# Transformer blocks with several attention kinds, gating and a feed-forward layer

A Trainium2 kernel in Tile, and a series of changes to it. Each change is traced through the code, then its result is given.

The kernel runs two layers over 256 tokens, then a second block and a feed-forward part, with the residual `x` kept in SBUF. The operands of the projections and of the attention products are split into a high and a low F32R part, and `fm`, `tok` and `av_passes` add three matmul products per block in a PSUM bank. `attn1` sends attention units through `pipeline` in stages, and between stages `pump` advances the generator `proj1`, which emits the projections of the same layer except the output one. RMS statistics are squares summed in `acc`, in places with the last one left in `sq`, and reduced over partitions by a matmul with `ones`, then turned into a scale by `rstd`. Tile derives all semaphores from the tile accesses, and the `bufs` of each tag limit how many tiles of it are live.

## The inputs

The reference program's inputs, by name, type and shape:

~~~text
x: float32 [1, 256, 1024]
mem: float32 [1, 256, 1024]
norm_g: float32 [2, 1024]
w_in: float32 [2, 1024, 3584]
mem_norm_g: float32 [2, 1024]
w_mem_kv: float32 [2, 1024, 512]
w_out: float32 [2, 1024, 1024]
final_norm_g: float32 [1024]
meta_tokens_2: float32 [16, 1024]
pre_mix_gain_2: float32 [1, 1024]
w_in_2: float32 [1, 1024, 6656]
b_gate_2: float32 [1, 2048]
attn_sink_2: float32 [1, 16]
lambda_q1_2: float32 [1, 64]
lambda_k1_2: float32 [1, 64]
lambda_q2_2: float32 [1, 64]
lambda_k2_2: float32 [1, 64]
diff_subln_gain_2: float32 [1, 128]
w_branch_swa_2: float32 [1, 1024, 1024]
w_branch_diff_2: float32 [1, 1024, 1024]
w_out_2: float32 [1, 1024, 1024]
post_mix_gain_2: float32 [1, 1024]
pre_ffn_gain_2: float32 [1, 1024]
w_ffn_in_2: float32 [1, 1024, 5632]
w_ffn_out_2: float32 [1, 2816, 1024]
post_ffn_gain_2: float32 [1, 1024]
~~~

## The kernel

This version passes the check below. Parts that the changes do not touch are left out, as marked.

~~~python
import math
from contextlib import ExitStack, contextmanager
import numpy as np
import concourse.bass as bass
import concourse.tile as tile
from concourse import mybir
from concourse._compat import with_exitstack
F32 = mybir.dt.float32
F32R = mybir.dt.float32r
BF = mybir.dt.bfloat16
AF = mybir.ActivationFunctionType
ALU = mybir.AluOpType
AX = mybir.AxisListType
AHEAD = 120
R1 = 6.0
R2 = 6.0
R3 = 3.0
R4 = 12.0
R5 = 5.0
F0 = 8
F1 = 7
F2 = 8
FX = 7
EARLY = 4
TAIL = 2
P = 128
T = 256
M = 16
TM = T + M
EPS = 1e-6
NEG = -1e30
LN_EXP = "natural_log_exp_and_others"
EXP_TANH = "exp_and_others"
SILU = "silu_and_others"
LAMBDA_INIT = 0.8 - 0.6 * math.exp(-0.3 * 0)
DFF_T = 22
# ... lines 37 to 65 left out
STREAM = stream_layout()
G_NORM, G_MEM, G_FINAL, G_PREMIX, G_POSTMIX, G_PREFFN, G_POSTFFN, G_BGATE, G_SUBLN = 0, 16, 32, 40, 48, 56, 64, 72, 88
NG = 89
C_ID, C_TRI, C_MU, C_ML, C_MS = 0, 128, 256, 384, 512
C_B1 = 640
C_B2 = C_B1 + 1024
NC_ = C_B2 + 512 + 2 * TM
@with_exitstack
def kernel_body(ctx: ExitStack, tc: tile.TileContext, xT, memT, metaT, wall, gpack, lamv, sinkv, cpack, gpost, out):
    nc = tc.nc
    PE, ACT, DVE, POOL, SP = nc.tensor, nc.scalar, nc.vector, nc.gpsimd, nc.sync
    wp = ctx.enter_context(tc.tile_pool(name="wp", bufs=4))
    cp = ctx.enter_context(tc.tile_pool(name="cp", bufs=1))
    wk = ctx.enter_context(tc.tile_pool(name="wk", bufs=2))
    at = ctx.enter_context(tc.tile_pool(name="at", bufs=2))
    b1 = ExitStack()
    p1 = b1.enter_context(tc.tile_pool(name="p1", bufs=1))
    ps = ctx.enter_context(tc.tile_pool(name="ps", bufs=2, space=bass.MemoryType.PSUM))
    def table(name):
        return tc.keep_in_program_order(ACT.preload_act_table_set(name))
    def f(t):
        return t.bitcast(F32)
    @contextmanager
    def sooner(n):
        tc.cur_priority -= n
        yield
        tc.cur_priority += n
    def bank(tag):
        return ps.tile([P, 512], F32, tag=tag, name=tag, bufs=2)
    ring = [0]
    def wbank():
        ring[0] += 1
        return bank(("pj", "s", "t", "o")[ring[0] % 4])
    def mm(o, lhsT, rhs, start, stop):
        return PE.matmul(o, lhsT, rhs, start=start, stop=stop, skip_group_check=True)
# ... lines 101 to 103 left out
    def w_dma(half=None):
# ... lines 105 to 109 left out
        if i not in raw:
            raw[i] = wp.tile([P, 1024], F32, tag="raw", name="raw")
# ... lines 112 to 115 left out
    def w_split(half=None, pin=False):
        i = st["split"]
        if i >= len(STREAM):
            return
        _, _, kt, cw = STREAM[i]
        n = kt * cw
        if i not in split:
            split[i] = (wp.tile([P, 1024], F32R, tag="wh", name="wh"), wp.tile([P, 1024], F32R, tag="wl", name="wl"))
        h, l = split[i]
        c = slice(0, n) if half is None else slice(half * n // 2, (half + 1) * n // 2)
        hilo(h[:, c], l[:, c], raw[i][:, c], pin=pin)
        if half != 0:
            raw.pop(i)
            split[i] = tuple(a[:, :n].rearrange("p (k c) -> p k c", c=cw) for a in (h, l))
            st["split"] = i + 1
# ... lines 131 to 137 left out
    def ahead():
        if st["split"] < st["use"] + 3:
            w_split()
        if st["dma"] < st["split"] + 4:
            w_dma()
    def fm(o, name, idx, rh, rl, n, start=True, kts=None, late=0, lo_last=False, feed=(3, 11)):
        wh, wl = w_next(name, idx)
        kts = list(kts or range(wh.shape[1]))
        cut = len(kts) - late
        seq = [(k, w) for ks in (kts[:cut], kts[cut:]) for w in (0, 1) for k in ks] if lo_last else \
            [(k, w) for k in kts for w in (0, 1)]
        for j, (k, w) in enumerate(seq):
            if w == 0:
                mm(o, wh[:, k, :], rh[:, k, :n], start and j == 0, False)
                mm(o, wh[:, k, :], rl[:, k, :n], False, False)
            else:
                mm(o, wl[:, k, :], rh[:, k, :n], False, j == len(seq) - 1)
            if j in feed:
                ahead()
            if j % 2:
                yield
    def tok(o, name, j, xh, xl):
        for half in range(2):
            wh, wl = w_next(name, 2 * j + half)
            for k in range(4):
                kk = 4 * half + k
                for t in range(2):
                    a = half == 0 and k == 0
                    z = kk == 7
                    s = slice(t * P, (t + 1) * P)
                    ot = o[:, t * 256:(t + 1) * 256]
                    mm(ot, xh[:, kk, s], wh[:, k, :], a and t == 0, False)
                    mm(ot, xh[:, kk, s], wl[:, k, :], False, False)
                    mm(ot, xl[:, kk, s], wh[:, k, :], False, z)
                if k in (0, 2):
                    ahead()
                yield
    x = cp.tile([P, 8, T], F32, name="x")
    gp = cp.tile([P, NG], F32, name="gp")
# ... lines 177 to 183 left out
    cb = cp.tile([P, P], F32, name="cb")
    SP.dma_start(cb, cpack[:, :P])
    cm = at.tile([P, 512], F32, tag="rp2", name="cm")
    SP.dma_start(cm, cpack[:, P:640])
    w_dma()
    nsink = cp.tile([P, 16], F32, name="nsink")
    lv = wk.tile([P, T], F32, tag="ut", name="lv", bufs=1)
    mem = p1.tile([P, 8, T], F32, name="mem")
    table(LN_EXP)
    eps = cp.tile([P, 1], F32, name="eps")
    POOL.memset(eps, EPS)
    nln2 = cp.tile([P, 1], F32, name="nln2")
    POOL.memset(nln2, -math.log(2.0))
    ones = cp.tile([P, P], F32, name="ones")
    POOL.memset(ones, 1.0 / 1024.0)
    ident = cb
    identb = cp.tile([P, P], BF, name="identb")
    masks = cp.tile([P, 3, P], BF, name="masks")
    trin = cp.tile([P, 2, P], F32R, name="trin")
    def late_consts():
        DVE.tensor_copy(identb, ident)
        DVE.tensor_copy(masks.rearrange("p a b -> p (a b)"), cm[:, C_MU - P:C_MU + 384 - P])
        DVE.tensor_copy(trin[:, 0, :], cm[:, C_TRI - P:C_TRI])
        DVE.tensor_scalar(trin[:, 1, :], ident, 0.0, -1.0, op0=ALU.mult, op1=ALU.add)
    MU, ML, MS = masks[:, 0, :], masks[:, 1, :], masks[:, 2, :]
    def rstd(v, o, shape, add=EPS, pin=False):
        L = wk.tile(shape, F32, tag="rs_l", name="rs_l", bufs=1)
        y = wk.tile(shape, F32, tag="rs_y", name="rs_y", bufs=1)
        p = shape[0]
        keep = tc.keep_in_program_order if pin else (lambda i: i)
        keep(ACT.activation(L, v, AF.Ln, bias=eps[:p] if add else 0.0))
        keep(ACT.activation(y, L, AF.Exp, bias=nln2[:p], scale=-0.5))
        keep(ACT.activation(L, y, AF.Square, scale=2.0))
        DVE.scalar_tensor_tensor(L, v, add, L, op0=ALU.add, op1=ALU.mult)
        DVE.scalar_tensor_tensor(o, L, 3.0, y, op0=ALU.subtract, op1=ALU.mult, reverse0=True)
    def token_cols(r, rc):
        for j in range(2):
            d = wk.tile([P, T], F32, tag="sq", name="diag")[:, :P]
            DVE.scalar_tensor_tensor(d, r[:, j * P:(j + 1) * P], 1.0, ident, op0=ALU.mult, op1=ALU.mult,
                                     accum_out=rc[:, j:j + 1])
    def hilo(h, l, src, scale=None, pin=False, eng=DVE):
        if scale is None:
            i1 = ACT.activation(h, src, AF.Copy)
            i2 = eng.tensor_tensor(l, src, f(h), op=ALU.subtract)
        else:
            i1 = ACT.activation(h, src, AF.Copy, scale=scale)
            i2 = eng.scalar_tensor_tensor(l, src, scale, f(h), op0=ALU.mult, op1=ALU.subtract)
        if pin:
            tc.keep_in_program_order(i1)
            tc.keep_in_program_order(i2)
    def run(g):
        for _ in g:
            pass
    uh = cp.tile([P, 8, TM], F32R, name="uh")
    ul = cp.tile([P, 8, TM], F32R, name="ul")
    vth = p1.tile([P, 2, 8, 192], F32R, name="vth")
    vtl = p1.tile([P, 2, 8, 192], F32R, name="vtl")
# ... lines 241 to 243 left out
    mrs = p1.tile([P, T], F32, name="mrs")
    mrc = p1.tile([P, 2], F32, name="mrc")
    def squares(acc, sq, src, k, scale=1.0, pin=False, last=7):
        i = ACT.activation(sq if k else acc, src, AF.Square, scale=scale)
        if pin:
            tc.keep_in_program_order(i)
        if 0 < k < last:
            POOL.tensor_tensor(acc, acc, sq, op=ALU.add)
    def stat(o, *parts, start=True, pin=False):
        for n, a in enumerate(parts):
            i = mm(o, ones, a, start and n == 0, n == len(parts) - 1)
            if pin:
                tc.keep_in_program_order(i)
    def mem_split(l):
        S["mh"] = mh = p1.tile([P, 8, T], F32R, tag="mxh", name="mh")
        S["ml"] = ml = p1.tile([P, 8, T], F32R, tag="mxl", name="ml")
# ... lines 260 to 264 left out
    def meta_u():
        meta = p1.tile([P, 8, M], F32, tag="meta", name="meta")
        tc.keep_in_program_order(SP.dma_start(meta, metaT))
        macc = wk.tile([P, T], F32, tag="sq", name="macc")[:, :M]
        msq = wk.tile([P, T], F32, tag="sq2", name="msq")[:, :P].rearrange("p (a b) -> p a b", a=8)
        tc.keep_in_program_order(ACT.activation(msq, meta, AF.Square))
        DVE.tensor_reduce(macc, msq.rearrange("p k m -> p m k"), axis=AX.X, op=ALU.add)
        o = bank("s")
        mm(o[:, :M], ones, macc, True, True)
        rm = wk.tile([P, T], F32, tag="sq", name="rm")[:, :M]
        rstd(o[:, :M], rm, [P, M])
        for k in range(8):
            DVE.scalar_tensor_tensor(meta[:, k, :], meta[:, k, :], gp[:, G_PREMIX + k:G_PREMIX + k + 1], rm,
                                     op0=ALU.mult, op1=ALU.mult)
        hilo(uh[:, :, T:], ul[:, :, T:], meta)
    def mem_stats():
        acc = wk.tile([P, T], F32, tag="acc", name="acc")
        for k in range(8):
            sq = wk.tile([P, T], F32, tag="sq", name="sq")
            tc.keep_in_program_order(POOL.tensor_tensor(sq if k else acc, mem[:, k, :], mem[:, k, :], op=ALU.mult))
            if k:
                POOL.tensor_tensor(acc, acc, sq, op=ALU.add)
            yield
        o = bank("o")
        stat(o[:, :T], acc)
        rstd(o[:, :T], mrs, [P, T])
        token_cols(mrs, mrc)
    def x_split(k, g, pin=False):
        hilo(uh[:, k, :T], ul[:, k, :T], x[:, k, :], g, pin=pin)
    def rope(pt, n, C, S, hi, lo, two=False, pool=""):
        t1 = at.tile([P, 512], F32, tag="rp1", name="rp1")
        t2 = at.tile([P, 512], F32, tag="rp2", name="rp2")
        def v(t):
            return t[:, :512].rearrange("p (a b) -> p a b", a=2) if two else t[:, :n]
        def eng(c):
            return POOL if c in pool else DVE
        DVE.stream_shuffle(v(t2), v(pt), SHUF[0])
        DVE.tensor_tensor(v(t1), v(pt), C, op=ALU.mult)
        eng("s").tensor_tensor(v(t2), v(t2), S, op=ALU.mult)
        eng("a").tensor_tensor(v(t1), v(t1), v(t2), op=ALU.add)
        ACT.activation(hi, v(t1), AF.Copy)
        eng("l").tensor_tensor(lo, v(t1), f(hi), op=ALU.subtract)
    SHUF = [[i + 8 if i < 8 else i - 8 if i < 16 else i for i in range(32)]]
    def v_out(o, pair, hi_t, lo_t, scale=None):
        for t in range(2):
            src = o[:, t * 256:(t + 1) * 256].rearrange("p (a s d) -> p a s d", a=2, s=2)
            h = hi_t[:, t, pair:pair + 2, :].rearrange("p a (s d) -> p a s d", s=3)[:, :, 0:3:2, :]
            l = lo_t[:, t, pair:pair + 2, :].rearrange("p a (s d) -> p a s d", s=3)[:, :, 0:3:2, :]
            if scale is None:
                hilo(h, l, src)
            else:
                for a in range(2):
                    hilo(h[:, a], l[:, a], src[:, a], scale[:, t:t + 1])
    S = {}
    def flat(t):
        return t.rearrange("p a b -> p (a b)")
    def qk_tiles():
        return tuple(p1.tile([P, 2, T], F32R, tag="qk" + e, name="qk" + e, bufs=4) for e in "hl")
    def scaled(o, r):
        t = at.tile([P, 512], F32, tag="rp1", name="rp1")
        DVE.tensor_tensor(t.rearrange("p (a b) -> p a b", a=2), o.rearrange("p (a b) -> p a b", a=2), r, op=ALU.mult)
        return t
# ... lines 327 to 345 left out
    def proj1(l, gate, done, stats):
        crr = p1.tile([P, 4, T], F32, tag="cr1", name="cr1")
        if l:
            POOL.dma_start(flat(crr), cpack[:, C_B1:C_B1 + 1024])
        rr = p1.tile([P, 2, T], F32, tag="rr", name="rr")
        rc = p1.tile([P, 2], F32, tag="rc", name="rc")
        r = rr[:, 0, :]
        for i in range(3):
            g = qk_pair(f"sk{l}", f"sq{l}", i, i, f"s{i}", rr)
            if i == 1 and l == 0:
                tc.keep_in_program_order(SP.dma_start(flat(crr), cpack[:, C_B1:C_B1 + 1024]))
                tc.keep_in_program_order(SP.dma_start(nsink, bass.AP(tensor=sinkv.tensor, offset=sinkv.offset, ap=[[0, P], [1, 16]])))
                tc.keep_in_program_order(SP.dma_start(lv, bass.AP(tensor=lamv.tensor, offset=lamv.offset, ap=[[0, P], [1, 256]])))
                for k in range(0, 8, 4):
                    tc.keep_in_program_order(SP.dma_start(mem[:, k:k + 4, :], memT[:, k:k + 4, :]))
            if i == 0:
                for _ in range(12):
                    yield next(g)
                o = bank("o")
                stat(o[:, :T], *stats)
                rstd(o[:, :T], r, [P, T])
                DVE.tensor_scalar(rr[:, 1, :], r, 0.125, None, op0=ALU.mult)
                token_cols(r, rc)
            yield from g
        bg = mem_split(l)
        for j in range(3):
            o = bank("pj")
            for n, _ in enumerate(tok(o, f"v{l}", j, uh, ul)):
                if n % 2 == 1 or l == 0:
                    next(bg, None)
                yield
            v_out(o, 2 * j, vth, vtl, rc)
        run(bg)
        done.add("v")
        tc.keep_in_program_order(DVE.tensor_tensor(crr, crr, r[:, None, :].to_broadcast([P, 4, T]), op=ALU.mult))
        yield from mkv(l)
        yield from qk_pair(f"mq{l}", f"mq{l}", 0, 1, "mq", rr[:, 1:2, :].to_broadcast([P, 2, T]))
        done.add("mq")
        if l == 0:
            meta_u()
        for i in range(3):
            yield from qk_pair(f"bk{l}", f"bq{l}", i, i, f"b{i}", None, crr)
            done.add(f"b{i}")
        for i in range(4):
            o = bank("pj")
            yield from fm(o[:, :T], f"g{l}", 2 * i, uh, ul, T)
            yield from fm(o[:, T:], f"g{l}", 2 * i + 1, uh, ul, T, start=False)
            gi = gate[:, 2 * i:2 * i + 2, :]
            DVE.tensor_tensor(gi, o.rearrange("p (a b) -> p a b", a=2), r[:, None, :].to_broadcast([P, 2, T]),
                              op=ALU.mult)
            t = at.tile([P, 512], F32, tag="rp1", name="th1")
            ACT.activation(t, flat(gi), AF.Tanh, scale=0.5)
            DVE.scalar_tensor_tensor(flat(gi), t, 1.0, flat(gi), op0=ALU.add, op1=ALU.mult)
            done.add(f"g{i}")
        table(LN_EXP)
    class Pump:
        def __init__(self, g, done):
            self.g, self.done, self.n, self.over = g, done, 0, False
        def __call__(self, n):
# ... lines 405 to 409 left out
        def need(self, label):
            with sooner(-AHEAD):
                while label not in self.done:
                    assert not self.over, label
                    self(1)
    def pipeline(items, pump, per, stages=3):
        n = len(items)
        acc = 0.0
        for t in range(n + stages - 1):
            for s in range(stages):
                i = t - s
                if 0 <= i < n and s < len(items[i]):
                    with sooner(AHEAD):
                        items[i][s]()
                acc += per / stages
                k = int(acc)
                acc -= k
                pump(k)
    def soft_unit(score, n, tiles, dst, q0, out=None):
        c = {}
        def s0():
            o = bank("s")
            score(o)
            nm = at.tile([P, 1], F32, tag="nm", name="nm", bufs=4)
            DVE.tensor_reduce(nm, o[:, :n], axis=AX.X, op=ALU.max, negate=True)
            p = at.tile([P, TM], F32, tag="p", name="p", bufs=4)
            sm = at.tile([P, 1], F32, tag="sm", name="sm", bufs=4)
            ACT.activation(p[:, :n], o[:, :n], AF.Exp, bias=nm, accum_out=sm)
            c.update(p=p, sm=sm)
        def s1():
            p, sm = c["p"], c["sm"]
            r = at.tile([P, 1], F32, tag="r", name="r", bufs=4)
            DVE.reciprocal(r, sm)
            m = tiles * P
            ACT.activation(p[:, :m], p[:, :m], AF.Copy, scale=r)
            o = bank("t")
            for k in range(tiles):
                PE.transpose(o[:, k * P:(k + 1) * P], p[:, k * P:(k + 1) * P], ident)
            h, l = dst()
            hilo(h[:, :tiles, q0:q0 + P], l[:, :tiles, q0:q0 + P], o[:, :m].rearrange("p (k q) -> p k q", k=tiles))
        return s0, s1
    def av_passes(o, vh, vl, ph, pl, start, stop, q0=0):
        mm(o, vh, ph, start, False)
        mm(o, vh, pl, False, False)
        mm(o, vl, ph, False, stop)
    def attn1(l, pump, oall, gate, mix, late):
        PO, PH = {}, {}
        def av(pair, half, causal):
            ph, pl = PH.pop((pair, half))
            if half == 0:
                PO[pair] = bank("o")
            o = PO[pair]
            c = slice(64 * half, 64 * half + 128)
            for k in range(2):
                q0 = P if (causal and k == 1) else 0
                av_passes(o[:, q0:T], vth[:, k, pair, c], vtl[:, k, pair, c], ph[:, k, q0:T], pl[:, k, q0:T],
                          half == 0 and k == 0, half == 1 and k == 1)
            if half == 1:
                if f"g{pair // 2}" in pump.done:
                    DVE.tensor_tensor(oall[:, pair, :], o[:, :T], gate[:, pair, :], op=ALU.mult)
                    mix(pair)
                else:
                    ACT.activation(oall[:, pair, :], o[:, :T], AF.Copy)
                    late.append(pair)
        def new_p(pair, half):
            def g():
                if (pair, half) not in PH:
                    PH[pair, half] = (p1.tile([P, 2, T], F32R, tag="ph", name="ph", bufs=2),
                                      p1.tile([P, 2, T], F32R, tag="pl", name="pl", bufs=2))
                return PH[pair, half]
            return g
        def mem_unit(t, half, qt):
            r0 = 64 * half
            qh, ql = S["mq"]
            kh, kl = S["mk"]
            def score(o):
                qa, qb = qh[r0:r0 + 64, t, qt * P:(qt + 1) * P], ql[r0:r0 + 64, t, qt * P:(qt + 1) * P]
                mm(o[:, :T], qa, kh[r0:r0 + 64, t, :], True, False)
                mm(o[:, :T], qa, kl[r0:r0 + 64, t, :], False, False)
                mm(o[:, :T], qb, kh[r0:r0 + 64, t, :], False, True)
            s0, s1 = soft_unit(score, T, 2, new_p(6 + t, half), qt * P)
            return [s0, s1, (lambda: av(6 + t, half, False)) if qt else (lambda: None)]
        def mb_unit(i, half, qt):
            r0 = 64 * half
            n = (qt + 1) * P
            def score(o):
                h, l = S[f"b{i}"]
                rr = slice(r0, r0 + 64)
                qa, qb = h[rr, 1, qt * P:(qt + 1) * P], l[rr, 1, qt * P:(qt + 1) * P]
                mm(o[:, :n], qa, h[rr, 0, :n], True, False)
                mm(o[:, :n], qa, l[rr, 0, :n], False, False)
                mm(o[:, :n], qb, h[rr, 0, :n], False, False)
                mm(o[:, qt * P:n], identb, MU, False, True)
            s0, s1 = soft_unit(score, n, qt + 1, new_p(3 + i, half), qt * P)
            return [s0, s1, (lambda: av(3 + i, half, True)) if qt else (lambda: None)]
        def sb_unit(i, half):
            c = {}
            rr = slice(64 * half, 64 * half + 64)
            def s0():
                h, l = S[f"s{i}"]
                o = bank("s" if half else "t")
                for k, (c0, q0, n) in enumerate(((0, 0, T), (T, P, P))):
                    ks = slice(k * P, (k + 1) * P)
                    ot = o[:, c0:c0 + n]
                    mm(ot, h[rr, 0, ks], h[rr, 1, q0:q0 + n], k == 0, False)
                    mm(ot, h[rr, 0, ks], l[rr, 1, q0:q0 + n], False, False)
                    mm(ot, l[rr, 0, ks], h[rr, 1, q0:q0 + n], False, False)
                mm(o.rearrange("p (a b) -> p a b", a=2)[:, :, :P], identb, MS[:, None, :].to_broadcast([P, 2, P]), False, True)
                z = o[:, :384]
                e = p1.tile([P, 384], F32, bufs=2, tag="e", name="e")
                ACT.activation(e, z, AF.Abs)
                ACT.activation(e, e, AF.Exp, scale=-1.0)
                ACT.activation(e, e, AF.Ln, bias=1.0)
                DVE.scalar_tensor_tensor(e, z, 0.0, e, op0=ALU.max, op1=ALU.add)
                sh = p1.tile([P, 384], F32R, bufs=2, tag="sh", name="sh")
                sl = p1.tile([P, 384], F32R, bufs=2, tag="sl", name="sl")
                hilo(sh, sl, e)
                c.update(o=o, s=(sh, sl))
            def s1():
                o = c["o"]
                for a, s in enumerate(c["s"]):
                    mm(o[:, :384], trin[:, 0, :], s, False, False)
                    mm(o[:, P:T], trin[:, 1, :], s[:, T:384], False, a == 1)
                w = p1.tile([P, 384], F32, bufs=2, tag="e", name="w")
                ACT.activation(w, o[:, :384], AF.Exp)
                ph, pl = new_p(i, half)()
                for k, (c0, q0, n) in enumerate(((0, 0, T), (T, P, P))):
                    hilo(ph[:, k, q0:q0 + n], pl[:, k, q0:q0 + n], w[:, c0:c0 + n])
            return [s0, s1, lambda: av(i, half, True)]
        pump.need("v")
        pipeline([sb_unit(i, h) for i in range(3) for h in range(2)], pump, R1)
        pump.need("mq")
        items = [mem_unit(t, h, q) for t in range(2) for h in range(2) for q in range(2)]
        pipeline(items, pump, R2)
        for i in range(3):
            pump.need(f"b{i}")
        pipeline([mb_unit(i, h, q) for i in range(3) for h in range(2) for q in range(2)], pump, R3)
        pump(10 ** 6)
    r1 = cp.tile([P, T], F32, name="r1")
    r2 = cp.tile([P, T], F32, name="r2")
    gfp = cp.tile([P, 8], F32, name="gfp")
    DVE.tensor_tensor(gfp, gp[:, G_FINAL:G_FINAL + 8], gp[:, G_PREMIX:G_PREMIX + 8], op=ALU.mult)
    acc = wk.tile([P, T], F32, tag="acc", name="acc")
    for k in range(8):
        x_split(k, gp[:, G_NORM + k:G_NORM + k + 1], pin=True)
        if k in (1, 3):
            w_split(k // 2, pin=True)
    w_split(0, pin=True)
    w_split(1, pin=True)
    for k in range(8):
        sq = wk.tile([P, T], F32, tag="sq", name="sq")
        squares(acc, sq, x[:, k, :], k, pin=True, last=FX)
    late_consts()
    for l in range(2):
        gate = p1.tile([P, 8, T], F32, tag="ga", name="gate")
        oall = p1.tile([P, 8, T], F32, tag="oa", name="oall")
        done = set()
        pump = Pump(proj1(l, gate, done, (acc, sq) if (F0 if l else FX) == 7 else (acc,)), done)
        order = [0, 1, 2, 6, 7, 3, 4, 5]
        X = []
        late = []
        def mix(k):
            if not X:
                X.extend(p1.tile([P, 8, T], F32R, tag=e, name=e) for e in ("mxh", "mxl"))
            hilo(X[0][:, k, :], X[1][:, k, :], oall[:, k, :], 0.5)
        attn1(l, pump, oall, gate, mix, late)
        for k in late:
            DVE.tensor_tensor(oall[:, k, :], oall[:, k, :], gate[:, k, :], op=ALU.mult)
            mix(k)
        xh, xl = X
        acc = wk.tile([P, T], F32, tag="acc", name="acc")
        if l == 1:
            acc2 = wk.tile([P, T], F32, tag="acc", name="acc2")
        for k in range(8):
            o = wbank()
            run(fm(o[:, :T], f"o{l}", k, xh, xl, T, kts=order, lo_last=k >= 3))
            DVE.tensor_tensor(x[:, k, :], o[:, :T], x[:, k, :], op=ALU.add)
            x_split(k, gp[:, G_NORM + 8 + k:G_NORM + 9 + k] if l == 0 else gfp[:, k:k + 1])
            sq = wk.tile([P, T], F32, tag="sq", name="sq")
            squares(acc, sq, x[:, k, :], k, last=F1 if l else F0)
            if l == 1:
                sq2 = wk.tile([P, T], F32, tag="sq2", name="sq2")
                squares(acc2, sq2, x[:, k, :], k, scale=gp[:, G_FINAL + k:G_FINAL + k + 1], last=F1)
    b1.close()
    b2 = ExitStack()
    p2 = b2.enter_context(tc.tile_pool(name="p2", bufs=1, reuse_waits="tile"))
    cr2 = p2.tile([P, 512 + 2 * TM], F32, name="cr2")
    ACT.dma_start(cr2, cpack[:, C_B2:])
    hb = cp.tile([P, 16], F32, name="hb")
    DVE.tensor_scalar(hb, gp[:, G_BGATE:G_BGATE + 16], 0.5, None, op0=ALU.mult)
    gsub = cp.tile([P, 1], F32, name="gsub")
    DVE.tensor_scalar(gsub, gp[:, G_SUBLN:G_SUBLN + 1], 1.0 - LAMBDA_INIT, None, op0=ALU.mult)
    nlam = cp.tile([P, 1], F32, name="nlam")
    lt = wk.tile([P, T], F32, tag="sq", name="lt")[:, :P].rearrange("p (a b) -> p a b", a=2)
    lvv = lv.rearrange("p (a b c) -> p a b c", a=2, b=2)
    DVE.tensor_tensor(lt, lvv[:, :, 0, :], lvv[:, :, 1, :], op=ALU.mult)
    ls = p2.tile([P, 2], F32, tag="ls", name="ls", bufs=1)
    DVE.tensor_reduce(ls, lt, axis=AX.X, op=ALU.add)
    ACT.activation(ls, ls, AF.Exp)
    DVE.tensor_tensor(nlam, ls[:, 1:2], ls[:, 0:1], op=ALU.subtract)
    DVE.tensor_scalar(nlam, nlam, -LAMBDA_INIT, None, op0=ALU.add)
    DVE.tensor_scalar(nsink, nsink, -1.0, None, op0=ALU.mult)
    ones128 = p2.tile([P, P], F32, name="ones128")
    POOL.memset(ones128, 1.0 / 128.0)
    rc2 = cp.tile([P, 2], F32, name="rc2")
    wmask = p2.tile([P, 2 * T - 96], BF, name="wmask")
    POOL.memset(wmask, 0.0)
    POOL.tensor_copy(wmask[:, T + M:T + M + P], MU)
    POOL.tensor_copy(wmask[:, :P], ML)
    wmask = (wmask[:, P + M:P + M + TM], wmask[:, :TM])
    def norms2():
        o = bank("s")
        stat(o[:, :T], *((acc, sq) if F1 == 7 else (acc,)))
        stat(o[:, T:], *((acc2, sq2) if F1 == 7 else (acc2,)), start=False)
        t = wk.tile([P, T], F32, tag="ut", name="ut", bufs=1)
        DVE.tensor_scalar(t, o[:, :T], EPS, EPS * EPS, op0=ALU.mult, op1=ALU.add)
        DVE.tensor_tensor(t, t, o[:, T:], op=ALU.add)
        rstd(t, r2, [P, T], 0.0)
        token_cols(r2, rc2)
        DVE.tensor_tensor(cr2[:, :512].rearrange("p (a b) -> p a b", a=2), cr2[:, :512].rearrange("p (a b) -> p a b", a=2),
                          r2[:, None, :].to_broadcast([P, 2, T]), op=ALU.mult)
        c = cr2[:, 512:].rearrange("p (a b) -> p a b", a=2)[:, :, :T]
        DVE.tensor_tensor(c, c, r2[:, None, :].to_broadcast([P, 2, T]), op=ALU.mult)
        rstd(o[:, :T], r1, [P, T])
    SHUF[0] = [i ^ 16 for i in range(32)]
    Cq, Sq, Ck, Sk = cr2[:, :T], cr2[:, T:512], cr2[:, 512:512 + TM], cr2[:, 512 + TM:]
    odh = p2.tile([P, 8, T], F32R, name="odh", tag="odh")
    odl = p2.tile([P, 8, T], F32R, name="odl", tag="odl")
    osh = p2.tile([P, 8, T], F32R, name="osh", tag="osh")
    osl = p2.tile([P, 8, T], F32R, name="osl", tag="osl")
    mg = p2.tile([P, 8, T], F32, name="mg")
    ga = p2.tile([P, 8, T], F32, name="ga")
    vah = p2.tile([P, 2, T], F32R, name="vah")
    val = p2.tile([P, 2, T], F32R, name="val")
    vam = p2.tile([P, T], F32R, name="vam")
    VM = [p2.tile([P, T], F32R, name=f"vm{i}") for i in range(2)]
    PM = [p2.tile([P, 512], F32R, name=f"pm{i}") for i in range(2)]
    for t in [vam] + VM + PM:
        POOL.memset(f(t), 0.0)
    def v_chunk(name, j, vm, hi, lo):
        vt = at.tile([P, 2, TM], F32, tag="vt", name="vt", bufs=1)
# ... lines 651 to 664 left out
        for t in range(2):
            hilo(hi[:, t, :], lo[:, t, :], o[:, t * T:(t + 1) * T], rc2[:, t:t + 1])
        ACT.activation(vm[0:M, :], em[:M, :T], AF.Copy)
        ACT.activation(vm[64:64 + M, :], em[:M, :T], AF.Copy)
        DVE.tensor_tensor(vm[32:48, :], em[:M, :T], f(vm)[0:M, :], op=ALU.subtract)
        yield
    D = {}
    def k_tile(name, i, tag, bufs):
        o = bank("o" if (name, i) == ("kb", 1) else "pj")
        yield from fm(o[:, :TM], name, i, uh, ul, TM)
        h = p2.tile([P, TM], F32R, tag=tag + "h", name=tag + "h", bufs=bufs)
        l = p2.tile([P, TM], F32R, tag=tag + "l", name=tag + "l", bufs=bufs)
        rope(o, TM, Ck, Sk, h, l, pool="sl" if (name, i) == ("kb", 0) else "s" if name == "kb" else "")
        D[tag, i] = (h, l)
    done = set()
    def wait(label):
        while label is not None and label not in done:
            yield
    def proj2(done):
        for j in range(4):
            yield from wait(f"A{j - 2}" if j >= 2 else None)
            hi = p2.tile([P, 2, T], F32R, tag="vbh", name="vbh", bufs=2)
            lo = p2.tile([P, 2, T], F32R, tag="vbl", name="vbl", bufs=2)
            yield from v_chunk("vb", j, VM[j % 2], hi, lo)
            D["vb", j] = (hi, lo)
            for h_ in (2 * j, 2 * j + 1):
                yield from k_tile("kb", h_, "kb", 3)
                o = bank("o" if h_ == 0 else "t" if h_ == 1 else "pj")
                yield from fm(o[:, :T], "qb", h_, uh, ul, T)
                h = p2.tile([P, T], F32R, tag="qbh", name="qbh", bufs=3)
                l = p2.tile([P, T], F32R, tag="qbl", name="qbl", bufs=3)
                rope(o, T, Cq, Sq, h, l, pool="sl")
                D["qb", h_] = (h, l)
                done.add(f"d{h_}")
        for i in range(2):
            yield from k_tile("ka", i, f"ka{i}", 1)
        yield from v_chunk("va", 0, vam, vah, val)
        done.add("va")
        for i in range(4):
            yield from wait(f"A{i + 2}" if i < 2 else f"W{i - 2}")
            o = bank("pj")
            yield from fm(o[:, :T], "qa", 2 * i, uh, ul, T)
            yield from fm(o[:, T:], "qa", 2 * i + 1, uh, ul, T, start=False)
            h = p2.tile([P, 2, T], F32R, tag="vbh", name="qah", bufs=2)
            l = p2.tile([P, 2, T], F32R, tag="vbl", name="qal", bufs=2)
            rope(o, T, Cq[:, None, :].to_broadcast([P, 2, T]), Sq[:, None, :].to_broadcast([P, 2, T]), h, l, two=True)
            D["qa", i] = (h, l)
            done.add(f"qa{i}")
# ... lines 713 to 721 left out
    def gate2(name, i, b0, g):
        o = bank("pj")
        yield from fm(o[:, :T], name, i, uh, ul, T)
        t = g[:, i, :]
        DVE.tensor_tensor(t, o[:, :T], r2, op=ALU.mult)
        ACT.activation(t, t, AF.Tanh, bias=hb[:, b0 + i:b0 + i + 1], scale=0.5)
    def qk_score(o, q, k, rr, qs, n):
        mm(o[:, :n], q[0][rr, qs], k[0][rr, :n], True, False)
        mm(o[:, :n], q[0][rr, qs], k[1][rr, :n], False, False)
        mm(o[:, :n], q[1][rr, qs], k[0][rr, :n], False, False)
    def meta_p(pm, src, c0):
        cs = slice(c0, c0 + P)
        ACT.activation(pm[0:M, cs], src, AF.Copy)
        ACT.activation(pm[32:48, cs], src, AF.Copy)
        DVE.tensor_tensor(pm[64:64 + M, cs], src, f(pm)[0:M, cs], op=ALU.subtract)
    def diff_unit(h, qt):
        c = {}
        qs = slice(qt * P, (qt + 1) * P)
        def s0():
            pump.need(f"d{h | 1}")
            for s in range(2):
                o = bank("s")
                qk_score(o, D["qb", h], D["kb", h], slice(64 * s, 64 * s + 64), qs, TM)
                nm = at.tile([P, 1], F32, tag="nm", name="nm", bufs=4)
                DVE.tensor_reduce(nm, o[:, :TM], axis=AX.X, op=ALU.max, negate=True)
                p = at.tile([P, TM], F32, tag="p", name="p", bufs=4)
                if s == 0:
                    c["sm"] = at.tile([P, 2], F32, tag="sm2", name="sm2", bufs=4)
                ACT.activation(p[:, :TM], o[:, :TM], AF.Exp, bias=nm, accum_out=c["sm"][:, s:s + 1])
                c[s] = p
        def s1():
            p0, p1_ = c[0], c[1]
            r = at.tile([P, 2], F32, tag="r2", name="r2", bufs=4)
            DVE.reciprocal(r, c["sm"])
            DVE.tensor_tensor(r[:, 1:2], r[:, 1:2], nlam, op=ALU.mult)
            ACT.activation(p1_[:, :TM], p1_[:, :TM], AF.Copy, scale=r[:, 1:2])
            DVE.scalar_tensor_tensor(p0[:, :TM], p0[:, :TM], r[:, 0:1], p1_[:, :TM], op0=ALU.mult, op1=ALU.add)
            o = bank("t")
            for k in range(2):
                PE.transpose(o[:, k * P:(k + 1) * P], p0[:, k * P:(k + 1) * P], ident)
            PE.transpose(o[:M, T:T + P], p0[:, T:TM], ident)
            if qt == 0:
                D["dp", h] = tuple(p2.tile([P, 2, 2, T], F32R, tag=e, name=e, bufs=2)[:, 0] for e in ("ph", "pl"))
            ph, pl = D["dp", h]
            hilo(ph[:, :, qs], pl[:, :, qs], o[:, :T].rearrange("p (k q) -> p k q", k=2))
            meta_p(PM[h % 2], o[:M, T:T + P], qt * P)
        def s2():
# ... lines 769 to 778 left out
            sq = wk.tile([P, T], F32, tag="sq", name="sq")
            ACT.activation(sq, o[:, :T], AF.Square)
            c["o"], c["sq"] = o, sq
            if e == 1:
                done.add(f"A{j}")
        def s3():
            if qt == 0:
                return
            o, sq = c["o"], c["sq"]
            mm(o[:, T:], ones128, sq, False, True)
            r = wk.tile([P, T], F32, tag="ut", name="rd", bufs=1)
            rstd(o[:, T:], r, [P, T])
            DVE.scalar_tensor_tensor(r, o[:, :T], gsub, r, op0=ALU.mult, op1=ALU.mult)
            hilo(odh[:, h, :], odl[:, h, :], r, eng=POOL)
        return [s0, s1, s2, s3]
    def swa_unit(g, j2, i, qt):
        a = g // 2
        j = 2 * a + j2
        h = 4 * j + 2 * (g % 2) + i
        rr = slice(64 * j2, 64 * j2 + 64)
        qs = slice(qt * P, (qt + 1) * P)
        c = {}
        key = ("sp", g, j2)
        def s0():
            pump.need(f"qa{g}")
            q = D["qa", g]
            o = bank("s")
            qk_score(o, (q[0][:, i, :], q[1][:, i, :]), D[f"ka{a}", a], rr, qs, TM)
            nm = at.tile([P, 1], F32, tag="nm", name="nm", bufs=4)
            p = at.tile([P, TM], F32, tag="p", name="p", bufs=4)
            sm = at.tile([P, 2], F32, tag="sm2", name="sm2", bufs=4)
            DVE.tensor_tensor_reduce(p, o[:, :TM], wmask[qt], -1.0, nsink[:, h:h + 1], ALU.add, ALU.min, nm)
            ACT.activation(p, p, AF.Exp, bias=nm, scale=-1.0, accum_out=sm[:, 0:1])
            ACT.activation(sm[:, 1:2], nsink[:, h:h + 1], AF.Exp, bias=nm, scale=-1.0)
            c.update(p=p, sm=sm)
        def s1():
            p, sm = c["p"], c["sm"]
            r = at.tile([P, 1], F32, tag="r", name="r", bufs=4)
            DVE.tensor_tensor(r, sm[:, 0:1], sm[:, 1:2], op=ALU.add)
            DVE.reciprocal(r, r)
            ACT.activation(p[:, :TM], p[:, :TM], AF.Copy, scale=r)
            o = bank("t")
            for k in range(2):
                PE.transpose(o[:, k * P:(k + 1) * P], p[:, k * P:(k + 1) * P], ident)
            PE.transpose(o[:M, T:T + P], p[:, T:TM], ident)
            if key not in D:
                D[key] = (p2.tile([P, 2, 2, T], F32R, bufs=2, tag="ph", name="ph"),
                          p2.tile([P, 2, 2, T], F32R, bufs=2, tag="pl", name="pl"))
            ph, pl = D[key]
            hilo(ph[:, :, i, qs], pl[:, :, i, qs], o[:, :T].rearrange("p (k q) -> p k q", k=2))
            meta_p(PM[j2], o[:M, T:T + P], i * T + qt * P)
        def s2():
            if qt == 0 or i == 0:
                return
            o = bank("o")
            js = slice(64 * j, 64 * j + 64)
            ph, pl = D.pop(key)
            for k in range(2):
                av_passes(o[:64, :], vah[:, k, js], val[:, k, js], flat(ph[:, k]), flat(pl[:, k]), k == 0, False)
            mm(o[:64, :], vam[:, js], PM[j2], False, True)
            for e in range(2):
                hh = h - 1 + e
                r0 = 64 * (hh % 2)
                hilo(osh[r0:r0 + 64, hh // 2, :], osl[r0:r0 + 64, hh // 2, :], o[:64, e * T:(e + 1) * T])
            if j2 == 1:
                done.add(f"W{g}")
        return [s0, s1, s2]
# ... lines 846 to 860 left out
    gmh, gml = (p2.tile([P, 2, 2, T], F32R, tag=e, name=e, bufs=2).rearrange("p a b c -> p (a b) c") for e in ("ph", "pl"))
    gpm = wk.tile([P, 8], F32, tag="gpm", name="gpm", bufs=1)
    DVE.tensor_tensor(gpm, gp[:, G_POSTMIX:G_POSTMIX + 8], gp[:, G_PREFFN:G_PREFFN + 8], op=ALU.mult)
    acc = wk.tile([P, T], F32, tag="acc", name="acc")
    for i in range(8):
        oo = wbank()[:, :T]
        run(fm(oo, "wo", i, odh, odl, T, feed=(3, 11) if i < 7 else ()))
        sq = wk.tile([P, T], F32, tag="sq", name="sq")
# ... lines 869 to 875 left out
    pinned = [False]
    def first_ffn(o, hi, lo, ks, start, stop):
        for e, (wh, wl) in enumerate(w0):
            ot = o[:, e * T:(e + 1) * T]
# ... lines 880 to 897 left out
    for n, k in enumerate(later + early):
        t = at.tile([P, 512], F32, tag="rp1", name="ut")[:, :T]
# ... lines 900 to 908 left out
    acc = wk.tile([P, T], F32, tag="acc", name="acc")
    for k in range(8):
        sq = wk.tile([P, T], F32, tag="sq", name="sq")
        squares(acc, sq, x[:, k, :], k, last=F2)
    b2.close()
    p3 = ctx.enter_context(tc.tile_pool(name="p3", bufs=1, reuse_waits="tile"))
    fh = p3.tile([P, DFF_T, T], F32R, name="fh")
    fl = p3.tile([P, DFF_T, T], F32R, name="fl")
    ot = p3.tile([P, 2, 2, 512], F32, name="ot")
    xt = p3.tile([P, 2, 2, 512], F32, name="xt")
    gpf = p3.tile([P, 2, 512], F32, name="gpf")
    ACT.dma_start(gpf, bass.AP(tensor=gpost.tensor, offset=gpost.offset, ap=[[0, P], [512, 2], [1, 512]]))
    rt = p3.tile([P, 2, 6], F32, name="rt")
    for i in range(DFF_T):
        t = at.tile([P, 512], F32, tag="rp1", name="rp1")
# ... lines 924 to 948 left out
    NC = DFF_T // 2
# ... lines 950 to 959 left out
    def fo_out(h, t, o):
        sq = at.tile([P, 512], F32, tag="rp1", name="sq5")
# ... lines 962 to 988 left out
def _feature_major(a):
    return np.ascontiguousarray(a.T.reshape(8, P, -1).transpose(1, 0, 2))
def _columns(v):
    return np.asarray(v).reshape(-1, P).T
def _chunk(w, k0, kt, c0, cw):
    return w[k0 * P:(k0 + kt) * P, c0:c0 + cw].reshape(kt, P, cw).transpose(1, 0, 2).reshape(-1)
def _pack_weights(w_in, w_mem_kv, w_out, w_in_2, w_bs, w_bd, w_out_2, w_ffn_in, w_ffn_out):
    quad = np.concatenate([np.arange(16), 32 + np.arange(16), 16 + np.arange(16), 48 + np.arange(16)])
    def heads(w):
        return w.reshape(w.shape[0], -1, 64)[:, :, quad].reshape(w.shape[0], -1)
# ... lines 999 to 1028 left out
def _tables():
# ... lines 1030 to 1039 left out
    C, S = np.ones((64, T), f32), np.zeros((64, T), f32)
    C[:8], C[8:16] = np.cos(ang), np.cos(ang)
    S[:8], S[8:16] = -np.sin(ang), np.sin(ang)
    C, S = np.tile(C, (2, 1)), np.tile(S, (2, 1))
# ... lines 1044 to 1048 left out
    C = np.concatenate([co[:16], co[:16], co[16:], co[16:]])
    S = np.concatenate([-si[:16], si[:16], -si[16:], si[16:]])
    C, S = np.tile(C, (2, 1)), np.tile(S, (2, 1))
# ... lines 1052 to 1068 left out
def kernel(**inputs):
# ... lines 1070 to 1073 left out
    args = [nc.dram_tensor(n, a.shape, mybir.dt.from_np(a.dtype), kind="ExternalInput").ap() for n, a in arrays.items()]
    args.append(nc.dram_tensor("out_0_dram", (T, 8 * P), F32, kind="ExternalOutput").ap())
# ... lines 1076 to 1080 left out
~~~

## The check

Each version is built for the chip and then run in the instruction-level simulator with its race detector on. The run must end, and the outputs must be finite and agree with the reference within bounds. A version can fail by a data race (a PSUM bank conflict among them), a semaphore race, a deadlock, NaN or inf, wrong values, a read of memory that it has not written, or a refusal by the build. The simulator fills memory that was never written with NaN and refuses most reads of bytes that still belong to an earlier tile. Tile gives a tile its slot at its first write; tiles of one tag take their slots in the order in which the code first writes them, while other ready work may be reordered; a deadlock over slots is found when the kernel is built.

## Change 1, to the kernel above

~~~diff
--- before.py
+++ after.py
@@ -198,14 +198,16 @@
     POOL.memset(ones, 1.0 / 1024.0)
     ident = cb
     identb = cp.tile([P, P], BF, name="identb")
-    masks = cp.tile([P, 3, P], BF, name="masks")
+    masks = cp.tile([P, 544], BF, name="masks")
+    POOL.memset(masks, 0.0)
     trin = cp.tile([P, 2, P], F32R, name="trin")
     def late_consts():
         DVE.tensor_copy(identb, ident)
-        DVE.tensor_copy(masks.rearrange("p a b -> p (a b)"), cm[:, C_MU - P:C_MU + 384 - P])
+        for c, a in ((272, C_MU), (0, C_ML), (416, C_MS)):
+            DVE.tensor_copy(masks[:, c:c + P], cm[:, a - P:a])
         DVE.tensor_copy(trin[:, 0, :], cm[:, C_TRI - P:C_TRI])
         DVE.tensor_scalar(trin[:, 1, :], ident, 0.0, -1.0, op0=ALU.mult, op1=ALU.add)
-    MU, ML, MS = masks[:, 0, :], masks[:, 1, :], masks[:, 2, :]
+    MS = masks[:, 416:]
     def rstd(v, o, shape, add=EPS, pin=False):
         L = wk.tile(shape, F32, tag="rs_l", name="rs_l", bufs=1)
         y = wk.tile(shape, F32, tag="rs_y", name="rs_y", bufs=1)
@@ -425,16 +427,20 @@
                 k = int(acc)
                 acc -= k
                 pump(k)
-    def soft_unit(score, n, tiles, dst, q0, out=None):
+    def soft_unit(score, n, tiles, dst, q0, mask=None):
         c = {}
         def s0():
             o = bank("s")
             score(o)
             nm = at.tile([P, 1], F32, tag="nm", name="nm", bufs=4)
-            DVE.tensor_reduce(nm, o[:, :n], axis=AX.X, op=ALU.max, negate=True)
             p = at.tile([P, TM], F32, tag="p", name="p", bufs=4)
             sm = at.tile([P, 1], F32, tag="sm", name="sm", bufs=4)
-            ACT.activation(p[:, :n], o[:, :n], AF.Exp, bias=nm, accum_out=sm)
+            if mask is None:
+                DVE.tensor_reduce(nm, o[:, :n], axis=AX.X, op=ALU.max, negate=True)
+                ACT.activation(p[:, :n], o[:, :n], AF.Exp, bias=nm, accum_out=sm)
+            else:
+                DVE.tensor_tensor_reduce(p[:, :n], o[:, :n], mask, -1.0, -NEG, ALU.add, ALU.min, nm)
+                ACT.activation(p[:, :n], p[:, :n], AF.Exp, bias=nm, scale=-1.0, accum_out=sm)
             c.update(p=p, sm=sm)
         def s1():
             p, sm = c["p"], c["sm"]
@@ -498,9 +504,8 @@
                 qa, qb = h[rr, 1, qt * P:(qt + 1) * P], l[rr, 1, qt * P:(qt + 1) * P]
                 mm(o[:, :n], qa, h[rr, 0, :n], True, False)
                 mm(o[:, :n], qa, l[rr, 0, :n], False, False)
-                mm(o[:, :n], qb, h[rr, 0, :n], False, False)
-                mm(o[:, qt * P:n], identb, MU, False, True)
-            s0, s1 = soft_unit(score, n, qt + 1, new_p(3 + i, half), qt * P)
+                mm(o[:, :n], qb, h[rr, 0, :n], False, True)
+            s0, s1 = soft_unit(score, n, qt + 1, new_p(3 + i, half), qt * P, masks[:, 400 - n:400])
             return [s0, s1, (lambda: av(3 + i, half, True)) if qt else (lambda: None)]
         def sb_unit(i, half):
             c = {}
@@ -612,11 +617,7 @@
     ones128 = p2.tile([P, P], F32, name="ones128")
     POOL.memset(ones128, 1.0 / 128.0)
     rc2 = cp.tile([P, 2], F32, name="rc2")
-    wmask = p2.tile([P, 2 * T - 96], BF, name="wmask")
-    POOL.memset(wmask, 0.0)
-    POOL.tensor_copy(wmask[:, T + M:T + M + P], MU)
-    POOL.tensor_copy(wmask[:, :P], ML)
-    wmask = (wmask[:, P + M:P + M + TM], wmask[:, :TM])
+    wmask = (masks[:, 144:416], masks[:, :TM])
     def norms2():
         o = bank("s")
         stat(o[:, :T], *((acc, sq) if F1 == 7 else (acc,)))
~~~

The change widens `masks` into one zero-filled 544-column strip that also replaces `wmask`, and moves the causal mask of `mb_unit` from a matmul with `MU` into a `tensor_tensor_reduce` in `soft_unit`. Two things are to be checked: whether each slice of `masks` lines its blocks up with the score columns, and whether `nm` and the negated `p` give `AF.Exp` the score minus its row maximum.

`late_consts` copies three 128-column blocks: `C_MU` to columns 272–399, `C_ML` to 0–127, `C_MS` to 416–543. `POOL.memset(masks, 0.0)` leaves zeros elsewhere, and Tile orders it before the copies. `masks[:, 400 - n:400]` is 272–399 for n = 128, the MU block alone, and 144–399 for n = 256: 128 zeros, then MU. The removed matmul added MU to `o[:, qt * P:n]`, the same columns. `masks[:, 144:416]` and `masks[:, :TM]` have 272 columns each and repeat the offsets of the old `wmask`, with MU at 272 and ML at 0.

The masked branch has the form of the call in `swa_unit`: factor -1.0, then `ALU.min` from a start value. So p = -(o + mask), and from -NEG = 1e30 the minimum gives nm = -(row maximum). With `scale=-1.0`, `AF.Exp` sees o + mask minus the maximum. The mask lies in SBUF, and the Trainium skill's page "PSUM — Partial Sum Buffer" allows one PSUM tensor input. `mem_unit` passes no mask and keeps the old branch.

Verdict: it passes the check.

Result: the version passed the check.

## Change 2, to the kernel above

~~~diff
--- before.py
+++ after.py
@@ -281,29 +281,27 @@
         acc = wk.tile([P, T], F32, tag="acc", name="acc")
         for k in range(8):
             sq = wk.tile([P, T], F32, tag="sq", name="sq")
-            tc.keep_in_program_order(POOL.tensor_tensor(sq if k else acc, mem[:, k, :], mem[:, k, :], op=ALU.mult))
-            if k:
-                POOL.tensor_tensor(acc, acc, sq, op=ALU.add)
+            squares(acc, sq, mem[:, k, :], k, pin=True)
             yield
         o = bank("o")
-        stat(o[:, :T], acc)
+        stat(o[:, :T], acc, sq)
         rstd(o[:, :T], mrs, [P, T])
         token_cols(mrs, mrc)
     def x_split(k, g, pin=False):
         hilo(uh[:, k, :T], ul[:, k, :T], x[:, k, :], g, pin=pin)
-    def rope(pt, n, C, S, hi, lo, two=False, pool=""):
+    def rope(pt, n, C, S, hi, lo, two=False, pool=False):
+        shp = [P, 512] if two else [P, n]
         t1 = at.tile([P, 512], F32, tag="rp1", name="rp1")
         t2 = at.tile([P, 512], F32, tag="rp2", name="rp2")
         def v(t):
             return t[:, :512].rearrange("p (a b) -> p a b", a=2) if two else t[:, :n]
-        def eng(c):
-            return POOL if c in pool else DVE
         DVE.stream_shuffle(v(t2), v(pt), SHUF[0])
         DVE.tensor_tensor(v(t1), v(pt), C, op=ALU.mult)
-        eng("s").tensor_tensor(v(t2), v(t2), S, op=ALU.mult)
-        eng("a").tensor_tensor(v(t1), v(t1), v(t2), op=ALU.add)
+        e = POOL if pool else DVE
+        e.tensor_tensor(v(t2), v(t2), S, op=ALU.mult)
+        DVE.tensor_tensor(v(t1), v(t1), v(t2), op=ALU.add)
         ACT.activation(hi, v(t1), AF.Copy)
-        eng("l").tensor_tensor(lo, v(t1), f(hi), op=ALU.subtract)
+        e.tensor_tensor(lo, v(t1), f(hi), op=ALU.subtract)
     SHUF = [[i + 8 if i < 8 else i - 8 if i < 16 else i for i in range(32)]]
     def v_out(o, pair, hi_t, lo_t, scale=None):
         for t in range(2):
@@ -371,7 +369,7 @@
         for j in range(3):
             o = bank("pj")
             for n, _ in enumerate(tok(o, f"v{l}", j, uh, ul)):
-                if n % 2 == 1 or l == 0:
+                if n % 3 == 2 or l == 0:
                     next(bg, None)
                 yield
             v_out(o, 2 * j, vth, vtl, rc)
@@ -517,7 +515,8 @@
                 mm(o.rearrange("p (a b) -> p a b", a=2)[:, :, :P], identb, MS[:, None, :].to_broadcast([P, 2, P]), False, True)
                 z = o[:, :384]
                 e = p1.tile([P, 384], F32, bufs=2, tag="e", name="e")
-                ACT.activation(e, z, AF.Abs)
+                DVE.scalar_tensor_tensor(e, z, -1.0, z, op0=ALU.mult, op1=ALU.min) if False else \
+                    ACT.activation(e, z, AF.Abs)
                 ACT.activation(e, e, AF.Exp, scale=-1.0)
                 ACT.activation(e, e, AF.Ln, bias=1.0)
                 DVE.scalar_tensor_tensor(e, z, 0.0, e, op0=ALU.max, op1=ALU.add)
~~~

The change computes the squares in `mem_stats` through `squares`, makes `pool` in `rope` a single truth value, thins the steps of `bg` in layer 1, and wraps the `AF.Abs` call in a conditional. Two things are to be checked: whether `acc` and the last `sq` together hold all eight squares when `stat` reads them, and whether every operand that `rope` hands to `POOL` lies in SBUF.

`squares` has `last=7` as default. At k = 0 ACT writes `acc`; for k = 1 to 6 it writes `sq` and `POOL` adds that to `acc`; at k = 7 the test `0 < k < last` fails and the square stays in `sq`. After the loop `sq` names that tile, and `stat(o[:, :T], acc, sq)` applies `ones` to both in one group. Eight squares are counted once each.

In `rope` the PSUM source `pt` is read by `DVE.stream_shuffle` and by the `DVE` multiply with `C`. `POOL` gets `t2`, `S`, `lo`, `t1` and `hi`. The temporaries come from `at`, the printed callers take `S` from `cr2`, and `hi` and `lo` come from `p2`, all in SBUF. The string "s" now counts as true, which moves only the `lo` subtraction.

In layer 1 `bg` advances at n = 2 and 5 of each `tok`, and `run(bg)` finishes it before `done.add("v")`. The conditional tests `False`, so only the `AF.Abs` call is issued.

Verdict: it passes the check.

Result: the version passed the check.

## Change 3, to the kernel above

This one passes the check and is taken as given; a later change starts from it.

~~~diff
--- before.py
+++ after.py
@@ -517,7 +517,8 @@
                 mm(o.rearrange("p (a b) -> p a b", a=2)[:, :, :P], identb, MS[:, None, :].to_broadcast([P, 2, P]), False, True)
                 z = o[:, :384]
                 e = p1.tile([P, 384], F32, bufs=2, tag="e", name="e")
-                ACT.activation(e, z, AF.Abs)
+                DVE.scalar_tensor_tensor(e, z, -1.0, z, op0=ALU.mult, op1=ALU.min) if False else \
+                    ACT.activation(e, z, AF.Abs)
                 ACT.activation(e, e, AF.Exp, scale=-1.0)
                 ACT.activation(e, e, AF.Ln, bias=1.0)
                 DVE.scalar_tensor_tensor(e, z, 0.0, e, op0=ALU.max, op1=ALU.add)
@@ -537,13 +538,13 @@
                     hilo(ph[:, k, q0:q0 + n], pl[:, k, q0:q0 + n], w[:, c0:c0 + n])
             return [s0, s1, lambda: av(i, half, True)]
         pump.need("v")
-        pipeline([sb_unit(i, h) for i in range(3) for h in range(2)], pump, R1)
+        pipeline([sb_unit(i, h) for i in range(3) for h in range(2)], pump, 8.0)
         pump.need("mq")
         items = [mem_unit(t, h, q) for t in range(2) for h in range(2) for q in range(2)]
-        pipeline(items, pump, R2)
+        pipeline(items, pump, 6.0)
         for i in range(3):
             pump.need(f"b{i}")
-        pipeline([mb_unit(i, h, q) for i in range(3) for h in range(2) for q in range(2)], pump, R3)
+        pipeline([mb_unit(i, h, q) for i in range(3) for h in range(2) for q in range(2)], pump, 3.0)
         pump(10 ** 6)
     r1 = cp.tile([P, T], F32, name="r1")
     r2 = cp.tile([P, T], F32, name="r2")
@@ -558,7 +559,7 @@
     w_split(1, pin=True)
     for k in range(8):
         sq = wk.tile([P, T], F32, tag="sq", name="sq")
-        squares(acc, sq, x[:, k, :], k, pin=True, last=FX)
+        squares(acc, sq, x[:, k, :], k, pin=True)
     late_consts()
     for l in range(2):
         gate = p1.tile([P, 8, T], F32, tag="ga", name="gate")
~~~

## Change 4, on top of change 3

~~~diff
--- before.py
+++ after.py
@@ -517,8 +517,7 @@
                 mm(o.rearrange("p (a b) -> p a b", a=2)[:, :, :P], identb, MS[:, None, :].to_broadcast([P, 2, P]), False, True)
                 z = o[:, :384]
                 e = p1.tile([P, 384], F32, bufs=2, tag="e", name="e")
-                DVE.scalar_tensor_tensor(e, z, -1.0, z, op0=ALU.mult, op1=ALU.min) if False else \
-                    ACT.activation(e, z, AF.Abs)
+                ACT.activation(e, z, AF.Abs)
                 ACT.activation(e, e, AF.Exp, scale=-1.0)
                 ACT.activation(e, e, AF.Ln, bias=1.0)
                 DVE.scalar_tensor_tensor(e, z, 0.0, e, op0=ALU.max, op1=ALU.add)
@@ -565,7 +564,7 @@
         gate = p1.tile([P, 8, T], F32, tag="ga", name="gate")
         oall = p1.tile([P, 8, T], F32, tag="oa", name="oall")
         done = set()
-        pump = Pump(proj1(l, gate, done, (acc, sq) if (F0 if l else FX) == 7 else (acc,)), done)
+        pump = Pump(proj1(l, gate, done, (acc, sq)), done)
         order = [0, 1, 2, 6, 7, 3, 4, 5]
         X = []
         late = []
@@ -583,14 +582,14 @@
             acc2 = wk.tile([P, T], F32, tag="acc", name="acc2")
         for k in range(8):
             o = wbank()
-            run(fm(o[:, :T], f"o{l}", k, xh, xl, T, kts=order, lo_last=k >= 3))
+            run(fm(o[:, :T], f"o{l}", k, xh, xl, T, kts=order))
             DVE.tensor_tensor(x[:, k, :], o[:, :T], x[:, k, :], op=ALU.add)
             x_split(k, gp[:, G_NORM + 8 + k:G_NORM + 9 + k] if l == 0 else gfp[:, k:k + 1])
             sq = wk.tile([P, T], F32, tag="sq", name="sq")
-            squares(acc, sq, x[:, k, :], k, last=F1 if l else F0)
+            squares(acc, sq, x[:, k, :], k)
             if l == 1:
                 sq2 = wk.tile([P, T], F32, tag="sq2", name="sq2")
-                squares(acc2, sq2, x[:, k, :], k, scale=gp[:, G_FINAL + k:G_FINAL + k + 1], last=F1)
+                squares(acc2, sq2, x[:, k, :], k, scale=gp[:, G_FINAL + k:G_FINAL + k + 1])
     b1.close()
     b2 = ExitStack()
     p2 = b2.enter_context(tc.tile_pool(name="p2", bufs=1, reuse_waits="tile"))
~~~

The change removes the conditional around `AF.Abs`, always passes `(acc, sq)` to `proj1`, lets every `squares` call in the layer loop use its default `last`, and drops `lo_last` from the output projection. Two things are to be checked: whether layer 0's final `sq` stays live and is counted once by layer 1's `stat`, and whether `fm` in its new order accumulates every product between its start and stop.

In layer 0's output loop k = 0 writes `acc`, `POOL` now adds k = 1 to 6 alone, and square 7 stays in `sq`. `proj1(l, gate, done, (acc, sq))` is called at the top of l = 1, when both names still mean those tiles; `mem_stats` has its own local `sq`. In `proj1` the `stat` stands before `token_cols`, whose two `diag` tiles share the two-slot tag "sq". The first takes the other slot, and the second waits for the `stat` matmul, which is earlier code. Eight squares are counted once. The opening squares and layer 1's loop already ran with a `last` of 7, and `norms2` still adds `sq` and `sq2` because `F1` is 7.

With `lo_last` false, `seq` lists (k, 0) and (k, 1) for the eight k of `order`: 16 entries and 24 matmuls, `wh` with `rh` and `rl`, then `wl` with `rh`. Entry 0 has w = 0 and carries start; entry 15 has w = 1 and carries stop. The other order held the same entries.

Verdict: it passes the check.

Result: the version passed the check.

## Change 5, on top of change 2

~~~diff
--- before.py
+++ after.py
@@ -281,10 +281,12 @@
         acc = wk.tile([P, T], F32, tag="acc", name="acc")
         for k in range(8):
             sq = wk.tile([P, T], F32, tag="sq", name="sq")
-            squares(acc, sq, mem[:, k, :], k, pin=True)
+            tc.keep_in_program_order(POOL.tensor_tensor(sq if k else acc, mem[:, k, :], mem[:, k, :], op=ALU.mult))
+            if k:
+                POOL.tensor_tensor(acc, acc, sq, op=ALU.add)
             yield
         o = bank("o")
-        stat(o[:, :T], acc, sq)
+        stat(o[:, :T], acc)
         rstd(o[:, :T], mrs, [P, T])
         token_cols(mrs, mrc)
     def x_split(k, g, pin=False):
@@ -515,8 +517,7 @@
                 mm(o.rearrange("p (a b) -> p a b", a=2)[:, :, :P], identb, MS[:, None, :].to_broadcast([P, 2, P]), False, True)
                 z = o[:, :384]
                 e = p1.tile([P, 384], F32, bufs=2, tag="e", name="e")
-                DVE.scalar_tensor_tensor(e, z, -1.0, z, op0=ALU.mult, op1=ALU.min) if False else \
-                    ACT.activation(e, z, AF.Abs)
+                ACT.activation(e, z, AF.Abs)
                 ACT.activation(e, e, AF.Exp, scale=-1.0)
                 ACT.activation(e, e, AF.Ln, bias=1.0)
                 DVE.scalar_tensor_tensor(e, z, 0.0, e, op0=ALU.max, op1=ALU.add)
@@ -673,7 +674,7 @@
         yield from fm(o[:, :TM], name, i, uh, ul, TM)
         h = p2.tile([P, TM], F32R, tag=tag + "h", name=tag + "h", bufs=bufs)
         l = p2.tile([P, TM], F32R, tag=tag + "l", name=tag + "l", bufs=bufs)
-        rope(o, TM, Ck, Sk, h, l, pool="sl" if (name, i) == ("kb", 0) else "s" if name == "kb" else "")
+        rope(o, TM, Ck, Sk, h, l, pool=(name, i) == ("kb", 0))
         D[tag, i] = (h, l)
     done = set()
     def wait(label):
@@ -692,7 +693,7 @@
                 yield from fm(o[:, :T], "qb", h_, uh, ul, T)
                 h = p2.tile([P, T], F32R, tag="qbh", name="qbh", bufs=3)
                 l = p2.tile([P, T], F32R, tag="qbl", name="qbl", bufs=3)
-                rope(o, T, Cq, Sq, h, l, pool="sl")
+                rope(o, T, Cq, Sq, h, l, pool=h_ == 0)
                 D["qb", h_] = (h, l)
                 done.add(f"d{h_}")
         for i in range(2):
@@ -788,7 +789,7 @@
             r = wk.tile([P, T], F32, tag="ut", name="rd", bufs=1)
             rstd(o[:, T:], r, [P, T])
             DVE.scalar_tensor_tensor(r, o[:, :T], gsub, r, op0=ALU.mult, op1=ALU.mult)
-            hilo(odh[:, h, :], odl[:, h, :], r, eng=POOL)
+            hilo(odh[:, h, :], odl[:, h, :], r)
         return [s0, s1, s2, s3]
     def swa_unit(g, j2, i, qt):
         a = g // 2
~~~

The change returns `mem_stats` to squaring and summing on `POOL`, passes `rope` a boolean true only for the first `kb` and `qb` tiles, and lets `hilo` in `diff_unit` use its default engine. Two things are to be checked: whether `acc` holds all eight squares when `stat` reads it alone, and whether `t2`, `lo` and `odl` stay ordered after their producers on the engines now chosen.

In `mem_stats` `POOL` writes the square of k = 0 into `acc` and those of k = 1 to 7 into `sq`. The branch `if k:` adds each of the seven to `acc`. All these adds are issued before `stat(o[:, :T], acc)`, and Tile makes the matmul wait for the last write of `acc`. The one tile holds all eight squares.

`pool=(name, i) == ("kb", 0)` and `pool=h_ == 0` are booleans, so `e` is `POOL` for these two tiles and `DVE` for the other tiles of these two calls. On either engine the chain is the same: `DVE` shuffles into `t2`, `e` multiplies it by `S`, `DVE` adds it into `t1`, ACT copies `hi`, and `e` writes `lo` from `t1` and `hi`. Every step reads a tile that an earlier one wrote, so Tile orders it behind that one, on one engine too. `hilo` without `eng` subtracts on `DVE`, after ACT has written `odh`. Its source `r` has one slot of "ut", so the next `rd` waits for both reads.

Verdict: it passes the check.

Result: the version passed the check.

## Change 6, on top of change 1

~~~diff
--- before.py
+++ after.py
@@ -433,14 +433,10 @@
             o = bank("s")
             score(o)
             nm = at.tile([P, 1], F32, tag="nm", name="nm", bufs=4)
+            DVE.tensor_reduce(nm, o[:, :n], axis=AX.X, op=ALU.max, negate=True)
             p = at.tile([P, TM], F32, tag="p", name="p", bufs=4)
             sm = at.tile([P, 1], F32, tag="sm", name="sm", bufs=4)
-            if mask is None:
-                DVE.tensor_reduce(nm, o[:, :n], axis=AX.X, op=ALU.max, negate=True)
-                ACT.activation(p[:, :n], o[:, :n], AF.Exp, bias=nm, accum_out=sm)
-            else:
-                DVE.tensor_tensor_reduce(p[:, :n], o[:, :n], mask, -1.0, -NEG, ALU.add, ALU.min, nm)
-                ACT.activation(p[:, :n], p[:, :n], AF.Exp, bias=nm, scale=-1.0, accum_out=sm)
+            ACT.activation(p[:, :n], o[:, :n], AF.Exp, bias=nm, accum_out=sm)
             c.update(p=p, sm=sm)
         def s1():
             p, sm = c["p"], c["sm"]
~~~

The change replaces both branches on `mask` in `soft_unit` with one path that takes `nm` by `tensor_reduce` and applies `AF.Exp` directly to the scores in `o`. Two things are to be checked: whether `nm` has the sign that the `bias` of `AF.Exp` needs, and whether the scores of `mb_unit` carry their causal mask by the time the maximum and `AF.Exp` read them.

`DVE.tensor_reduce` with `op=ALU.max, negate=True` writes minus the row maximum into `nm`. `AF.Exp` adds `bias=nm` to `o[:, :n]` at scale 1, so the exponent is the score minus its maximum. The sign is right, and `mem_unit`, which has no mask, gets correct weights.

In the version it starts from, the scores of `mb_unit` end with `mm(o[:, :n], qb, h[rr, 0, :n], False, True)`; no matmul adds MU. The mask reaches `soft_unit` only as the argument `masks[:, 400 - n:400]`, and the new body has no line that reads `mask`. So the maximum, `AF.Exp` and `sm` cover all n raw columns. `av` with `causal` drops only the block k = 1 for queries below 128; inside each diagonal 128 × 128 block nothing separates later keys. Query 0 should weigh one key and weighs 128; query r of each 128-row block takes 127 - r keys too many. Both the weights and the normaliser are false for pairs 3 to 5 in both layers, and `oall` carries finite wrong values into `x`.

Verdict: it gives wrong values.

Result: the version gave wrong values.

~~~text
output 0 (1, 256, 1024): relative error 1.054e+00 (under 2e-2 is asked for); farthest at (0, 47, 678): -42.71733093261719 for 41.231597900390625
~~~
